# A change to a kernel

A Trainium2 kernel in raw Bass. Each change is traced through the code before it is run; then its result is given, and at the end why.

## The inputs

From the reference program:

~~~python
D_MODEL = 1024
BATCH = 1
SEQ = 1024
DEPTH = 1
DEC_BATCH = 8
DEC_SEQ = 4
PAST_LEN = 1024
PAGE_SIZE = 128
NSA_HEADS = 8
NSA_GROUPS = 2
NSA_HPG = NSA_HEADS // NSA_GROUPS
HEAD_DIM = 64
CMP_STRIDE = 16
CMP_LEN = 2 * CMP_STRIDE
CMP_HID = HEAD_DIM
SLC_BLOCK = 64
N_SEL = 16
WINDOW = 512
Q_BLOCK = 128
GLA_HEADS = 4
GLA_DK = 64
GLA_DV = 128
GLA_GATE_RANK = 16
GLA_TAU = 16.0
GLA_CHUNK = 64
D_FF = -(-8 * D_MODEL // (3 * 256)) * 256
EPS = 1e-6
NSA_Q = NSA_HEADS * HEAD_DIM
NSA_KV = 2 * NSA_GROUPS * HEAD_DIM
NSA_GATE = 3 * NSA_HEADS
GLA_QK = GLA_HEADS * GLA_DK
GLA_V = GLA_HEADS * GLA_DV
SPLIT_SIZES = (NSA_Q, NSA_KV, NSA_KV, NSA_KV, NSA_GATE, GLA_QK, GLA_QK, GLA_V, GLA_GATE_RANK, GLA_V, 2 * D_MODEL)
SPLIT_POINTS = tuple(int(s) for s in np.cumsum(SPLIT_SIZES)[:-1])
D_IN = sum(SPLIT_SIZES)
kernel_name = 'hybrid_nsa_gla_adaln_decoder_step'
~~~

The reference program's inputs, by name, type and shape:

~~~text
x_prompt: float32 [1, 1024, 1024]
x_sample: float32 [8, 4, 1024]
cache_cmp_kv: float32 [1, 80, 128, 2, 2, 64]
cache_slc_kv: float32 [1, 80, 128, 2, 2, 64]
state_win_kv: float32 [1, 8, 512, 2, 2, 64]
state_gla: float32 [1, 8, 4, 64, 128]
page_table: int32 [8, 8]
c_prompt: float32 [1, 1024]
c_sample: float32 [8, 1024]
w_ada: float32 [1, 1024, 6144]
b_ada: float32 [1, 6144]
g_pre_mix: float32 [1, 1024]
g_post_mix: float32 [1, 1024]
w_in: float32 [1, 1024, 4904]
cmp_w1_k: float32 [1, 2048, 64]
cmp_b1_k: float32 [1, 64]
cmp_w2_k: float32 [1, 64, 64]
cmp_pe_k: float32 [1, 32, 64]
cmp_w1_v: float32 [1, 2048, 64]
cmp_b1_v: float32 [1, 64]
cmp_w2_v: float32 [1, 64, 64]
cmp_pe_v: float32 [1, 32, 64]
w_gla_a2: float32 [1, 16, 256]
b_gla_a: float32 [1, 256]
gla_norm_g: float32 [1, 128]
w_nsa_o: float32 [1, 512, 1024]
w_gla_o: float32 [1, 512, 1024]
w_out: float32 [1, 1024, 1024]
g_pre_ffn: float32 [1, 1024]
g_post_ffn: float32 [1, 1024]
w_ff_gate: float32 [1, 1024, 2816]
w_ff_up: float32 [1, 1024, 2816]
w_ff_down: float32 [1, 2816, 1024]
~~~

## The kernel

This version passes the check below. Parts that the changes do not touch are left out, as marked.

~~~python
from contextlib import ExitStack
import numpy as np
import concourse.bacc as bacc
import concourse.bass as bass
from concourse import mybir
from concourse.bass_utils import run_bass_kernel_spmd
F32 = mybir.dt.float32
I32 = mybir.dt.int32
ALU = mybir.AluOpType
ACT = mybir.ActivationFunctionType
X = mybir.AxisListType.X
P = 128
D = 1024
KD = D // P
SEQ = 1024
QT = SEQ // P
NB = 8
DS = 4
ST = NB * DS
T = SEQ + ST
TT = QT + 1
# ... lines 22 to 26 left out
WIN = 512
HD = 64
HP = 4
GD = 2 * HD
# ... lines 31 to 37 left out
NCOND = 1 + NB
# ... lines 39 to 57 left out
Z_Q, Z_KC, Z_KS, Z_KW, Z_QG, Z_KG, Z_VC, Z_VS, Z_VW, Z_VG, ZU = 0, 4, 5, 6, 7, 9, 11, 12, 13, 14, 18
# ... lines 59 to 67 left out
        self.slots = raw
# ... lines 69 to 76 left out
def allocate(nc, ctx):
# ... lines 78 to 81 left out
    def sem(name):
        return nc.alloc_semaphore(name)
    m.sb, m.sem = sb, sem
    m.ps = ctx.enter_context(nc.psum_tensor("ps", [P, 8, 512], F32))
    m.ring = sb("ring", [P, SLOTS, KD, P])
# ... lines 87 to 89 left out
    at = [sum(sizes[:i]) for i in range(6)]
# ... lines 91 to 94 left out
    m.vtm = m.big[:, at[3]:at[4]].rearrange("p (i b c) -> p i b c", i=TT, b=2)
    m.work = m.big[:, at[4]:at[5]]
# ... lines 97 to 107 left out
    m.ident = sb("ident", [P, P])
# ... lines 109 to 116 left out
    m.cT = sb("conditions", [P, KD, 32])
    m.fold = sb("condition_fold", [P, NCOND])
    m.ada_rows = m.work[:, 3500:3756]
# ... lines 120 to 128 left out
    m.narrow = m.work[:, 3840:3840 + KD * 64].rearrange("p (k n) -> p k n", n=64)
    m.narrow_in = sem("narrow_columns_in")
    ogf = m.oglaT[:, :, :].rearrange("p a b -> p (a b)")
    m.B = [ogf[:, p * T:(p + 1) * T] for p in range(2)]
    m.past_in = [sem(f"past_in_buffer{b}") for b in range(4)]
    m.att_past = m.acc[:, 0:1024]
    m.att_win = m.work[:, 2816:3456]
    m.att_cvb = m.vgf[:, 4480:4608]
    m.att_cm = m.work[:, 3760:4272].rearrange("p (i n) -> p i n", n=64)
# ... lines 138 to 143 stand in the diff
def w_block(w, col, rows=D, n=P):
    return w.rearrange("(k p) n -> p k n", p=P)[:, :rows // P, col:col + n]
def dyn_block(w, unit):
    return w.rearrange("(k p) n -> p k n", p=P)[:, :, bass.ds(unit * P, P)]
def product(pe, out, w, rhs, first=True, last=True):
    nk = w.shape[1]
    for k in range(nk):
        ins = pe.matmul(out, w[:, k, :], rhs(k), start=first and k == 0, stop=last and k == nk - 1)
    return ins
def load_page(sp, m, I, cache, batch, j, out, done):
    page = sp.value_load(m.pt[0:1, bass.ds(batch * NPAGE + j, 1)], min_val=0, max_val=m.n_pool - 1)
# ... lines 155 to 179 stand in the diff
    dve.tensor_tensor(m.modT[:, a:b, :], m.modT[:, a:b, :], col(V_BADA + a, b - a), ALU.add).then_inc(step, 1)
    dve.wait_ge(step, 1)
# ... lines 182 to 190 left out
def load_first_layer(sp, w, to, g, done):
    r = slice(64 * g, 64 * g + 64)
    sp.dma_start(to[r, :, r], w[0].rearrange("(t d) h -> d t h", d=HD)).then_inc(done, 16)
# ... lines 194 to 207 left out
def stage_prepare(m, I, O):
    nc, ps = m.nc, m.ps
    xs = m.zT[:, 0:9, 0:D]
    rows = m.work[:, 0:P]
# ... lines 212 to 222 left out
    id0, rows_T, rows_out = m.sem("ident_ready"), m.sem("rows_transposed"), m.sem("row_columns_ready")
# ... lines 224 to 239 left out
    one = m.work[:, 900:901]
# ... lines 241 to 247 left out
    with nc.Block() as block:
        @block.sync
        def _(sp):
            sp.dma_start(m.pt[:, :], I["page_table"].rearrange("b j -> (b j)").unsqueeze(0)).then_inc(pt_in, 16)
            for r0, a, n in ((V_BADA, I["b_ada"], 48), (V_GPRE, I["g_pre_mix"], 8), (V_GPOST, I["g_post_mix"], 8),
                             (V_GPRE2, I["g_pre_ffn"], 8), (V_GPOST2, I["g_post_ffn"], 8)):
                sp.dma_start(rows[r0:r0 + n, :], a.rearrange("o (a b) -> (o a) b", b=P)).then_inc(vec_in, 16)
# ... lines 255 to 264 left out
            def pair(it, first):
# ... lines 266 to 280 left out
        def _(pool):
# ... lines 282 to 286 left out
            pool.affine_select(out=m.ident[:, :], in_=m.ident[:, :], compare_op=ALU.not_equal, fill=1.0, base=0,
                               pattern=[[-1, P]], channel_multiplier=1).then_inc(id0, 1)
# ... lines 289 to 308 left out
        def _(pe):
# ... lines 310 to 319 left out
            def turn(kv, it):
                first = kv == 0 and isinstance(it, int)
# ... lines 322 to 438 left out
        def _(dve):
# ... lines 440 to 472 left out
            def pair(it, first):
# ... lines 474 to 485 left out
            dve.wait_ge(sq_done, TT)
# ... lines 487 to 511 left out
def load_query_unit(sp, m, I, u, slot):
    for g in range(2):
        sp.dma_start(m.ring[:, slot, :, g * HD:(g + 1) * HD],
                     w_block(I["w_in"][0], C_Q + (4 * g + u) * HD, n=HD)).then_inc(m.w_in[slot], 16)
def stage_project(m, I, O):
    nc, ps = m.nc, m.ps
    NS = 4
    sgT = m.work[0:24, 0:T]
    kst = m.work[:, 1088:1088 + NS * 512].rearrange("p (b c n) -> p b c n", b=NS, c=4)
    made, right, left = m.sem("z_products"), m.sem("h_sums_for_z"), m.sem("z_weight_sums")
# ... lines 522 to 524 left out
    soft_step, lg_ok, cum_mm, b_ok = (m.sem("softplus_steps"), m.sem("log_gates_ready"), m.sem("log_gates_cumulated"),
                                      m.sem("cumulated_copied"))
    lg, soft = m.vgf[:, 0:2304], m.vgf[:, 2304:4608]
# ... lines 528 to 534 stand in the diff
    QU = 4
    PAIRS = ZU // 2
# ... lines 537 to 539 left out
    s_at = [[block4(m.work[:, 1088 + 1024 * i + 512 * x:1088 + 1024 * i + 512 * (x + 1)]) for x in range(2)]
            + [block4(m.acc[:, 512 * i:512 * (i + 1)])] for i in range(2)]
    sets = [Quarters(m, (2 * i, 2 * i + 1), s_at[i]) for i in range(2)]
# ... lines 543 to 545 left out
    og = m.oglaT[:, :, :].rearrange("p a b -> p (a b)")
    vt = m.vtm[:, :, :, :].rearrange("p i b c -> p (i b c)")
# ... lines 548 to 554 stand in the diff
    JOINS = ("c11", "u2", "u4", "u3", "c22", "c12", "c21")
    READ_LAST = {"P2": "c11", "P6": "u2", "P5": "c22", "P7": "u3", "P3": "c12", "P4": "c21"}
# ... lines 557 to 560 left out
    def stores(i):
        n = P if i < QT else ST
        def rows(name, half):
            if i < QT:
                a = O[name + "_p"][0, 0].rearrange("t a g d -> t (a g d)")
                first = i * P if name != "win" else i * P - (SEQ - WIN)
                return a[first:first + P, half * GD:(half + 1) * GD]
            a = O[name + "_s"][0].rearrange("b t a g d -> b t (a g d)")
            return a[:, WIN - DS:WIN, half * GD:(half + 1) * GD] if name == "win" else a[:, :, half * GD:(half + 1) * GD]
        if i < QT:
            both = O["cmp_p"][0, 0].rearrange("t a g d -> t a (g d)")[i * P:(i + 1) * P]
# ... lines 572 to 582 stand in the diff
            sp.dma_start(wa2[0:RANK, :], I["w_gla_a2"][0]).then_inc(a2_in, 16)
            sp.dma_start(wa2[RANK:RANK + 1, :], I["b_gla_a"]).then_inc(a2_in, 16)
            for u in range(1, PAIRS):
                if u >= 2:
                    sp.wait_ge(made, 7 * (u - 1))
                for x in range(2):
                    slot = sets[u % 2].slots[x]
                    if u < QU // 2:
# ... lines 591 to 603 stand in the diff
                           I["state_win_kv"][0].rearrange("b t a g d -> b t (a g d)")[:, DS:WIN]).then_inc(
                               win_copied, 16)
# ... lines 606 to 609 left out
            pool.memset(triS, 1.0 / 16).then_inc(tri_ok, 1)
            n = 2
            for ap, lo, hi in ((tri.rearrange("p (c t) -> p c t", c=2), [[64, 2], [1, 64]], [[-64, 2], [0, 64]]),
                               (triS.rearrange("p (c t) -> p c t", c=8), [[4, 8], [1, 4]], [[-4, 8], [0, 4]])):
                for pattern, mult in ((lo, -1), (hi, 1)):
                    pool.wait_ge(tri_ok, n)
# ... lines 616 to 621 stand in the diff
                pool.tensor_tensor(q.s1, q.a21, q.a22, ALU.add).then_inc(left, 1)
                pool.wait_ge(left, 4 * u + 1)
# ... lines 624 to 631 left out
        def _(pe):
# ... lines 633 to 649 left out
            def freed(u, x):
                n = place[u, x] - 4
                if n < 0:
                    if x in ("P2", "P6"):
                        pe.wait_ge(x_ok, 1)
                    if x == "P5":
                        pe.wait_ge(x_ok, 2)
                    return
                v, y = order[n]
                if y == "cum":
                    pe.wait_ge(b_ok, v + 1)
                elif y == "P1":
                    pe.wait_ge(copied, v + 1)
                else:
                    pe.wait_ge(joined, joined_at(v, READ_LAST[y]))
            def one(u, x, rows, cols):
# ... lines 666 to 668 left out
                ins.then_inc(made, 1)
            def cumulate(p):
# ... lines 671 to 675 left out
                ins.then_inc(cum_mm, 1)
            for u in range(PAIRS):
                q = sets[u % 2]
                for slot in q.slots:
                    pe.wait_ge(m.w_in[slot], 16 * (l0[slot] + 2 + u // 2))
# ... lines 681 to 692 left out
                one(u, "P4", q.a22, t4)
                if u < 2:
# ... lines 695 to 706 stand in the diff
                n = P if i < QT else ST
                tok = slice(i * P, i * P + n)
                if i >= 2:
                    pe.wait_ge(rows_act, i - 1)
                    pe.wait_ge(rows_dve, 2 * (i - 1))
                b = 3 * (i % 2)
                for c, t in enumerate((Z_KC, Z_KS, Z_KW, Z_VC)):
                    ins = pe.transpose(ps[0:n, b, c * P:(c + 1) * P], m.zT[:, t, tok], m.ident[:, :])
                ins.then_inc(tposed, 1)
                for c, t in enumerate((Z_VS, Z_VW)):
# ... lines 717 to 724 left out
        def _(act):
# ... lines 726 to 736 left out
            for u in range(PAIRS):
                b = 2 * bank(u, "P1")
                act.wait_ge(made, 7 * u + 1)
                act.activation(quarter(u, 1, 0), ps[:, b:b + 2, 0:NH], ACT.Copy).then_inc(copied, 1)
            for i in range(TT):
                n = P if i < QT else ST
                act.wait_ge(tposed, 3 * i + 1)
                if i >= NS:
                    act.wait_ge(rows_out[i % NS], stored[i - NS])
                act.activation(kst[0:n, i % NS], ps[0:n, 3 * (i % 2)].rearrange("p (c n) -> p c n", c=4),
                               ACT.Copy).then_inc(rows_act, 1)
        @block.vector
        def _(dve):
# ... lines 750 to 760 left out
            dve.tensor_copy(lg[:, 0:2048], ps[:, 0:4, :].rearrange("p a b -> p (a b)")).then_inc(x_ok, 1)
            dve.tensor_copy(lg[0:ST, 2048:2304], ps[0:ST, 4, 0:256]).then_inc(x_ok, 1)
# ... lines 763 to 771 left out
            def join(u, to, x, name):
                b = 2 * bank(u, name)
                dve.wait_ge(made, 7 * u + PRODUCTS.index(name) + 1)
                dve.tensor_tensor(to, x, ps[:, b:b + 2, 0:NH], ALU.add).then_inc(joined, 1)
            for u in range(PAIRS):
# ... lines 777 to 786 left out
                join(u, p, p, "P4")
                if u < 2:
# ... lines 789 to 798 stand in the diff
                dve.wait_ge(tposed, 3 * i + 2)
                if i < QT:
                    dve.tensor_copy(m.gates[:, i, :], ps[:, b + 1, 256:280])
                dve.tensor_copy(m.vtm[0:n, i], ps[0:n, b + 1, 0:256].rearrange("p (c n) -> p c n", c=2)).then_inc(
                    rows_dve, 1)
                dve.wait_ge(tposed, 3 * i + 3)
                dve.tensor_copy(m.vg[0:n, i], ps[0:n, b + 2, :].rearrange("p (c n) -> p c n", c=4)).then_inc(
                    rows_dve, 1)
    m.loads = [l0[s] + (6, 6, 5, 5, 0, 0)[s] for s in range(SLOTS)]
def keep(pool, done, ap, pattern, base, mult):
# ... lines 809 to 814 stand in the diff
    ogf = m.oglaT[:, :, :].rearrange("p a b -> p (a b)")
    W = m.work
    D2 = [tail[:, i * T:(i + 1) * T] for i in range(2)]
    S = tail[:, 0:17 * GDV].rearrange("p (c v) -> p c v", v=GDV)
    E2 = [tail[:, 2176 + i * T:2176 + (i + 1) * T] for i in range(2)]
    kl = tail[:, 4288:4288 + 2048].rearrange("p (i c k) -> p i c k", i=QT, c=2)
    sqb = [tail[:, 4288 + 512 * i:4288 + 512 * i + 512] for i in range(2)]
    S0 = E2[0][:, 0:NB * GDV].rearrange("p (b v) -> p b v", v=GDV)
    B = m.B
# ... lines 824 to 831 stand in the diff
    ss, ms, rec, rstd = (W[:, 64 * i:64 * i + TT * GH] for i in range(4))
    klB = kl[0:ST].rearrange("p i c k -> p (i c) k")[:, 0:NB, :]
    klS = W[0:ST, 2112:2112 + P]
    s0_in, gla_out = m.sem("sample_states_in"), m.sem("gla_states_stored")
    cst = m.sem("gla_masks_steps")
# ... lines 837 to 843 left out
    sq, nrm, nrm_own, oT, ow = (m.sem("gla_squares"), m.sem("gla_rstd"), m.sem("gla_norm_steps"), m.sem("gla_transposed"),
                           m.sem("gla_written"))
# ... lines 846 to 908 stand in the diff
                    ins = pe.transpose(ps[:, i // 4, (i % 4) * P:(i % 4 + 1) * P], k[:, i * P:(i + 1) * P], m.ident[:, :])
                ins.then_inc(kl_T, 1)
                pe.wait_ge(kl_done, 5 * p + 4)
                for j in range(2 * QT):
                    if j >= 4:
                        pe.wait_ge(s_done, 32 * p + 2 * (j - 4) + 2)
# ... lines 915 to 921 stand in the diff
                    for c, (a, b) in enumerate(((Kd, Qd), (Ko, Qo))):
# ... lines 923 to 927 left out
                def sums(i):
# ... lines 929 to 932 left out
                    for c in range(2):
                        for hh in range(2):
                            r = slice(64 * hh, 64 * hh + 64)
                            bank = 4 + 2 * (i % 2) + hh
# ... lines 937 to 975 left out
            for i in range(TT):
# ... lines 977 to 980 left out
                for h in range(GH):
                    ins = pe.transpose(ps[:, i % 4, h * P:h * P + n], m.vg[0:n, i, h, :], m.ident[0:n, 0:n])
# ... lines 983 to 1003 stand in the diff
                    for g in range(2):
# ... lines 1005 to 1010 stand in the diff
                n = P if i < QT else ST
# ... lines 1012 to 1015 left out
            act.wait_ge(nrm, TT + 2)
            act.activation(rstd, rec, ACT.Sqrt).then_inc(sq, 1)
            act.wait_ge(sq, TT + 1)
            for i in range(TT):
                n = P if i < QT else ST
                act.wait_ge(oT, i + 1)
                act.activation(m.oglaT[:, :, i * P:i * P + n], ps[:, i % 4, :].rearrange("p (h t) -> p h t", h=GH)[:, :, 0:n],
                               ACT.Copy, scale=m.vecT[:, V_GNORM:V_GNORM + 1]).then_inc(ow, 1)
        @block.vector
        def _(dve):
# ... lines 1026 to 1035 left out
            for p in range(2):
# ... lines 1037 to 1043 left out
                dve.tensor_scalar(D2[0], D2[0], -40.0, 40.0, ALU.max, ALU.min).then_inc(d_ready, 1)
                dve.tensor_tensor(blocks(D2[1], CH), blocks(b, CH), at(b, CH, 31), ALU.subtract).then_inc(d_ready, 1)
                dve.wait_ge(e_ready, 8 * p + 1)
                dve.scalar_tensor_tensor(out=Qd, in0=E2[0], scalar=GDK ** -0.5, in1=q, op0=ALU.mult,
                                         op1=ALU.mult).then_inc(m_done, 1)
                dve.wait_ge(e_ready, 8 * p + 2)
                dve.tensor_tensor(Kd, E2[1], k, ALU.mult).then_inc(m_done, 1)
                dve.tensor_tensor(blocks(D2[0], CH), at(b, CH, CH - 1), blocks(b, CH), ALU.subtract)
                chain(dve.tensor_tensor(blocks(D2[0], DS, SEQ, T), at(b, DS, DS - 1, SEQ, T), blocks(b, DS, SEQ, T),
                                        ALU.subtract))
                dve.sem_inc(d_ready, 1)
# ... lines 1055 to 1061 stand in the diff
                dve.tensor_tensor(half(Ko, 0), half(E2[1], 0), half(k, 0), ALU.mult).then_inc(m_done, 1)
                dve.wait_ge(m_done, 6 * p + 4)
                dve.wait_ge(e_ready, 8 * p + 5)
                dve.scalar_tensor_tensor(out=q, in0=E2[0], scalar=GDK ** -0.5, in1=q, op0=ALU.mult,
                                         op1=ALU.mult).then_inc(m_done, 1)
                dve.wait_ge(e_ready, 8 * p + 6)
                dve.tensor_tensor(k, E2[1], k, ALU.mult).then_inc(m_done, 1)
# ... lines 1069 to 1097 left out
                dve.tensor_tensor(amS.rearrange("p (h t) -> p h t", h=2),
                                  ps[0:ST, 1:3, 0:ST],
                                  mS.unsqueeze(1).to_broadcast([ST, 2, ST]), ALU.mult).then_inc(smp, 1)
                dve.tensor_copy(eiB.rearrange("p (b x) -> p b x", x=ST + DS)[:, :, 0:DS],
                                q[:, SEQ:T].rearrange("p (b s) -> p b s", s=DS)).then_inc(smp, 1)
# ... lines 1103 to 1120 left out
            dve.wait_ge(nrm, TT)
            dve.tensor_scalar(ms, ss, 1.0 / GDV, EPS, ALU.mult, ALU.add).then_inc(nrm, 1)
            dve.wait_ge(nrm, TT + 1)
            dve.reciprocal(rec, ms).then_inc(nrm, 1)
            dve.wait_ge(sq, TT + 1)
# ... lines 1126 to 1130 left out
def stage_compress(m, I, O):
    nc, ps = m.nc, m.ps
# ... lines 1133 to 1138 left out
    with nc.Block() as block:
# ... lines 1140 to 1172 left out
        def _(act):
            act.activation(kt[1].rearrange("p t n -> p n t"),
                           m.zT[:, Z_VC, 0:SEQ].rearrange("p (n t) -> p n t", t=CS), ACT.Copy).then_inc(kt_done, 1)
# ... lines 1176 to 1178 left out
        def _(dve):
            dve.wait_ge(kt_done, 1)
            dve.tensor_copy(kt[0].rearrange("p t n -> p n t"),
                            m.zT[:, Z_KC, 0:SEQ].rearrange("p (n t) -> p n t", t=CS)).then_inc(kt_done, 1)
# ... lines 1183 to 1189 left out
def stage_samples(m, I, O):
    nc, ps = m.nc, m.ps
    W, tail = m.work, m.tail
    RB = 2 * HP * DS
# ... lines 1194 to 1201 left out
    S = tail[:, 2048:3104]
# ... lines 1203 to 1215 left out
    on, gt = W[:, 2400:2528], W[:, 2528:2592]
# ... lines 1217 to 1232 left out
    win = I["state_win_kv"][0].rearrange("b (j p) a g d -> p b j (a g d)", p=P)
    KJ = [0, NPAGE, WIN // P]
    ada_used, mod_step = m.sem("modulation_units_used"), m.sem("rest_of_modulation_steps")
    ada_first = [m.sem(f"first_modulation_unit_in_slot{s}") for s in range(4)]
# ... lines 1237 to 1243 stand in the diff
        return q * 2 * BQ + (br - 1) * BQ + b
    with nc.Block() as block:
# ... lines 1246 to 1252 stand in the diff
                    for b in range(BQ):
                        for j in range(NPAGE):
                            load_page(sp, m, I, "cache_slc_kv", BQ * q + b, j, kv[b][:, j, :], kv_in[q][b])
                for b in range(BQ):
# ... lines 1257 to 1261 left out
                    sp.dma_start(kw[b % 2], win[:, n, :, 0:GD]).then_inc(k_in[b % 2], 16)
                    sp.dma_start(vw[:, b], win[:, n, :, GD:2 * GD]).then_inc(v_in, 16)
        @block.gpsimd
        def _(pool):
# ... lines 1266 to 1268 left out
            pool.iota(iota, [[1, 32]], base=0, channel_multiplier=0, allow_small_or_imprecise_dtypes=True).then_inc(c_pool, 1)
            pool.iota(ints[:, 0:1], [[0, 1]], base=0, channel_multiplier=1).then_inc(c_pool, 1)
            pool.iota(intf, [[1, P]], base=0, channel_multiplier=0).then_inc(c_pool, 1)
# ... lines 1272 to 1274 left out
            pool.affine_select(out=sel, in_=sel, compare_op=ALU.not_equal, fill=1.0, base=0,
                               pattern=[[-8, 3], [-1, HP], [-HP, 2], [0, HD]], channel_multiplier=1).then_inc(c_pool, 1)
            b16 = blk.rearrange("p (c t) -> p c t", t=16)
            keep(pool, None, b16, [[-16, 8], [0, 16]], 0, 1).then_inc(c_pool, 1)
# ... lines 1279 to 1288 stand in the diff
            def ada(n):
                for _ in range(n):
                    j = next(pairs)
                    if j:
                        pe.wait_ge(rows_ok, j)
                        ada_turn(pe, m)
                    for c in range(2):
                        if j < 2:
                            pe.wait_ge(ada_first[2 * j + c], 16)
                        else:
                            pe.wait_ge(ada_in[2 * (j % 2) + c], 16 * (j // 2))
                    ada_product(pe, m, j % 2).then_inc(ada_used, 2)
# ... lines 1301 to 1318 left out
            for r, (q, br) in enumerate(seq):
                rows = lambda b: slice(RB * b, RB * b + RB)
# ... lines 1321 to 1375 left out
                pe.transpose(ps[:, 2, 2 * P:3 * P], on, m.ident[:, :]).then_inc(oT, 1)
            pe.wait_ge(rows_ok, NA)
            ada_turn(pe, m).then_inc(turned_last, 1)
        @block.scalar
        def _(act):
            pairs = iter(range(NA))
            def ada(n):
                for _ in range(n):
# ... lines 1384 to 1390 stand in the diff
                    ada(ADA[seq[r - 1][1]][2])
                if br:
                    for b in range(BQ):
# ... lines 1394 to 1397 left out
                        act.activation(KT[n % 2][:, 0:512], ps[:, 3 + 2 * (n % 2), :], ACT.Copy).then_inc(kt_act, 1)
# ... lines 1399 to 1404 left out
                if br == 0:
                    act.activation(PT[0:63, 0, :], ps[0:63, 5, 0:P], ACT.Copy).then_inc(pt_act, 1)
                else:
                    act.activation(PT[:, 0:4, :], ps[:, 5, :].rearrange("p (j r) -> p j r", j=4), ACT.Copy).then_inc(pt_act, 1)
# ... lines 1409 to 1411 left out
            ada_keep(act, m, 48 - 2).then_inc(turned_last, 1)
        @block.vector
        def _(dve):
# ... lines 1415 to 1442 left out
            for r, (q, br) in enumerate(seq):
# ... lines 1444 to 1489 left out
                for g in range(2):
# ... lines 1491 to 1493 left out
                    to = m.osT[gr, :, toks].rearrange("p h (b t) -> p h b t", t=DS)
# ... lines 1495 to 1504 left out
def attention_constants(pool, m, done):
    past, win, cm = m.att_past, m.att_win, m.att_cm
# ... lines 1507 to 1509 left out
    for ap, pattern, base, mult in ((past[:, 1024 - P:1024], [[-1, P]], 0, 1), (win[:, 0:P], [[1, P]], -1, -1),
                                    (win[:, 4 * P:5 * P], [[-1, P]], 0, 1), (cm, [[P, QT], [-CS, 64]], 1 - CL, 1)):
        pool.affine_select(out=ap, in_=ap, compare_op=ALU.is_ge, fill=NEG, base=base, pattern=pattern,
                           channel_multiplier=mult).then_inc(done, 1)
def stage_attention(m, I, O):
    nc, ps = m.nc, m.ps
    W, tail, vgf = m.work, m.tail, m.vgf
# ... lines 1517 to 1571 left out
    for p, (y, _) in enumerate(pieces):
        of_item.setdefault(y, []).append(p)
    def group(y):
# ... lines 1575 to 1597 left out
    freed = {}
    held_by = {0: None, 1: None}
    for y in scored:
        freed[y] = {held_by[s] for s in halves[y]} - {None}
# ... lines 1602 to 1604 left out
    with nc.Block() as block:
# ... lines 1606 to 1638 left out
        def _(pe):
# ... lines 1640 to 1682 left out
            def value(p):
# ... lines 1684 to 1865 left out
def stage_merge(m, I, O):
    nc, ps = m.nc, m.ps
# ... lines 1868 to 1883 left out
    made, right, left = m.sem("merge_products"), m.sem("h_sums"), m.sem("gate_weight_sums")
# ... lines 1885 to 1891 left out
    def joined_at(g, name, it=None):
# ... lines 1893 to 2113 left out
def stage_mix(m, I, O):
    nc, ps = m.nc, m.ps
# ... lines 2116 to 2124 left out
    x_in, summed, bank = m.sem("x_rows_in"), m.sem("mix_tile_summed"), [m.sem(f"mix_bank_free{b}") for b in range(6)]
# ... lines 2126 to 2307 left out
def stage_ffn_up(m, I, O):
    nc, ps = m.nc, m.ps
    l0 = m.loads
    quarter = lambda a: a.rearrange("p (k n) -> p k n", n=P)
    sets = [Quarters(m, (4, 5), (m.ring[:, 3, 0:4, :], quarter(m.acc[:, 0:512]), m.ring[:, 3, 4:8, :])),
# ... lines 2313 to 2320 left out
    two = lambda a: a.rearrange("p (n t) -> p n t", t=NH)
# ... lines 2322 to 2325 left out
    made, right, left = m.sem("seven_products"), m.sem("token_sums"), m.sem("weight_sums")
# ... lines 2327 to 2333 left out
    with nc.Block() as block:
        @block.sync
        def _(sp):
# ... lines 2337 to 2340 left out
            with sp.Fori(1, KF // 2) as it:
                for hh in range(2):
                    sp.wait_ge(made, it * 14 + (7 * hh - 7))
                    for c, w in enumerate(("w_ff_gate", "w_ff_up")):
                        slot = sets[hh].slots[c]
# ... lines 2346 to 2462 left out
DOWN_K = (4, 4, 3)
DOWN_SLOTS = (4, 0)
STEPS = [(s, u, c) for s in range(2) for u in range(KD // 2) for c in range(3)]
def load_down(sp, m, I, i):
    _, u, c = STEPS[i]
    slot = DOWN_SLOTS[i % 2]
    k = 2 * DOWN_K[c]
    v = I["w_ff_down"][0].rearrange("(k p) n -> p k n", p=P)[:, DOWN_ROWS[c]:DOWN_ROWS[c] + k, 2 * P * u:2 * P * (u + 1)]
    to = m.ring[:, slot:slot + 2].rearrange("p s k n -> p (s k n)").rearrange("p (k n) -> p k n", n=2 * P)
    sp.dma_start(to[:, 0:k], v).then_inc(m.w_in[slot], 16)
class Down:
    def __init__(self, m, i, sums):
        s, u, c = STEPS[i]
        slot, h = DOWN_SLOTS[i % 2], DOWN_K[c]
# ... lines 2477 to 2489 left out
def stage_ffn_down(m, I, O):
    nc, ps = m.nc, m.ps
# ... lines 2492 to 2499 left out
    rows = [m.products[:, T + D * i:T + D * (i + 1)] for i in range(4)]
    steps = [Down(m, i, sums[i % 2]) for i in range(len(STEPS))]
    N_STEP, N_SUM = len(STEPS), 2 * KD // 2
# ... lines 2503 to 2507 left out
    def bank(n, j):
        return (j - n) % 8
    made, left, right = m.sem("down_products"), m.sem("down_weight_sums"), m.sem("hidden_sums")
# ... lines 2511 to 2519 left out
    stored = [m.sem(f"y_stored{i}") for i in range(4)]
# ... lines 2521 to 2528 left out
    with nc.Block() as block:
# ... lines 2530 to 2562 left out
        def _(pe):
            for i, (s, u, c) in enumerate(STEPS):
                q, n, h = steps[i], i // 3, DOWN_K[c]
                slot, r = DOWN_SLOTS[i % 2], 4 * (3 * s + c)
# ... lines 2567 to 2571 left out
                def freed(e, count):
                    if c == 0 and n >= 1:
                        pe.wait_ge(e, count)
# ... lines 2575 to 2609 left out
        def _(act):
            def squares(n, x):
                s, unit = n // (N_SUM // 2), 2 * (n % (N_SUM // 2)) + x
# ... lines 2613 to 2635 left out
        def _(dve):
# ... lines 2637 to 2652 left out
            def weights(i):
                q, slot = steps[i], DOWN_SLOTS[i % 2]
# ... lines 2655 to 2730 left out
def build(nc, I, O, probe=None, upto=len(STAGES)):
# ... lines 2732 to 2739 left out
def kernel(**inputs):
    nc = bacc.Bacc("TRN2", target_bir_lowering=False, num_devices=1)
    arrays, I, O = {}, {}, {}
# ... lines 2743 to 2745 left out
        I[name] = nc.dram_tensor("in_" + name, a.shape, mybir.dt.from_np(a.dtype), kind="ExternalInput").ap()
    for name, shape in OUTS:
        O[name] = nc.dram_tensor("out_" + name, shape, F32, kind="ExternalOutput").ap()
# ... lines 2749 to 2751 left out
~~~

## The check

Each version is built for the chip and then run in the instruction-level simulator with its race detector on. The run must end, and the outputs must be finite and agree with the reference within bounds. A version can fail by a data race, a semaphore race, a deadlock, NaN or inf, wrong values, a read of memory that it has not written, or a refusal by the build. The simulator fills memory that was never written with NaN and refuses most reads of bytes that still belong to an earlier tile. The race detector takes semaphore waits and drains, with what follows from them, as order. Queue order serves between TensorE's matmuls and transposes, except in the row-tile case below; on another engine it does not order a compute instruction's write after an earlier compute instruction's read, whatever the distance. It also counts as data races, when nothing orders them, two engines on one PSUM bank and 32-partition quadrant, reads included; two matmuls from different row tiles of one tiling mode into one bank and quadrant; and two Pool instructions in which different Q7 cores both read or both write the same 16 partitions, the cores being counted from each operand's start partition. A wait on an engine's compute instruction covers its earlier compute instructions. Most reads of SBUF or PSUM bytes last written under another tensor's name are refused, padding included.

## Change 1, to the kernel above

~~~diff
--- before.py
+++ after.py
@@ -138,6 +138,11 @@
     m.hold = z[:, Z_QG * T:Z_QG * T + 1536]
     m.w_in = [sem(f"weights_in_slot{i}") for i in range(SLOTS)]
     m.w_used = sem("weight_units_used")
+    m.rows_out = [sem(f"rows_of_buffer{b}_stored") for b in range(4)]
+    m.mid_rows = m.work[:, 3592:3848]
+    m.mid_in = [sem(f"middle_modulation_units_in_slot{s}") for s in range(4)]
+    m.mask_pair = m.work[:, 3264:3520].rearrange("p (k t) -> p k t", k=2)
+    m.mask_new, m.batch_mask = m.work[0:ST, 3520:3552], m.work[0:ST, 3584:3592]
     m.loads = [0] * SLOTS
     m.used = 0
     return m
@@ -155,25 +160,28 @@
     src = I[cache][0].rearrange("n t a g d -> n t (a g d)")[bass.ds(page, 1)]
     sp.dma_start(out, src.rearrange("o t c -> t (o c)")).then_inc(done, 16)
 EARLY = 16
-LATER = 48 - EARLY
+MIDDLE = 24
+FIRST_LATE = EARLY + MIDDLE
+LATER = 48 - FIRST_LATE
 def load_ada_unit(e, m, I, unit, slot, done):
     e.dma_start(m.ring[:, slot], dyn_block(I["w_ada"][0], unit)).then_inc(done, 16)
-def ada_product(pe, m, pair, k0=0):
+def ada_product(pe, m, pair, bank=7):
     for k in range(KD):
         q = 32 * (k % 4)
-        ins = pe.matmul(m.ps[q:q + 32, 7, 0:2 * P], m.cT[:, k, :], m.ring[:, 2 * pair:2 * pair + 2, k, :],
+        ins = pe.matmul(m.ps[q:q + 32, bank, 0:2 * P], m.cT[:, k, :], m.ring[:, 2 * pair:2 * pair + 2, k, :],
                         start=k < 4, stop=k >= KD - 4)
     return ins
-def ada_turn(pe, m):
+def ada_turn(pe, m, bank=7, rows=None):
+    rows = m.ada_rows if rows is None else rows
     for c in range(2):
-        ins = pe.matmul(m.ps[:, 7, 256 + c * NCOND:256 + (c + 1) * NCOND], m.ada_rows[:, c * P:(c + 1) * P], m.fold[:, :],
+        ins = pe.matmul(m.ps[:, bank, 256 + c * NCOND:256 + (c + 1) * NCOND], rows[:, c * P:(c + 1) * P], m.fold[:, :],
                         start=True, stop=True)
     return ins
-def ada_keep(act, m, unit):
+def ada_keep(act, m, unit, bank=7):
     return act.activation(m.modT[:, bass.ds(unit, 2), :],
-                          m.ps[:, 7, 256:256 + 2 * NCOND].rearrange("p (u c) -> p u c", c=NCOND), ACT.Copy)
-def ada_rows(act, m):
-    return act.activation(m.ada_rows[:, :], m.ps[:, 7, 0:2 * P], ACT.Copy)
+                          m.ps[:, bank, 256:256 + 2 * NCOND].rearrange("p (u c) -> p u c", c=NCOND), ACT.Copy)
+def ada_rows(act, m, bank=7, rows=None):
+    return act.activation(m.ada_rows[:, :] if rows is None else rows, m.ps[:, bank, 0:2 * P], ACT.Copy)
 def modulation(m, dve, a, b, step):
     def col(v, n=8):
         return m.vecT[:, v:v + n].unsqueeze(2).to_broadcast([P, n, NCOND])
@@ -528,7 +536,7 @@
     tri, triS, wa2 = m.work[:, 3136:3264], m.work[0:ST, 3264:3296], m.work[0:RANK + 1, 3300:3556]
     ones_set = m.sem("gate_ones_set")
     tposed, rows_act, rows_dve = m.sem("z_tiles_transposed"), m.sem("rows_by_act"), m.sem("rows_by_dve")
-    rows_out = [m.sem(f"rows_of_buffer{b}_stored") for b in range(NS)]
+    rows_out, masks = m.rows_out, m.sem("recurrence_masks")
     win_copied = m.sem("window_rows_copied")
     w_in = I["w_in"][0]
     l0 = m.loads
@@ -548,7 +556,7 @@
     t1, t2, t4 = [a.rearrange("p (k t) -> p k t", t=HALF) for a in (og[:, W4:2 * W4], vt[:, 0:W4], soft[:, 0:W4])]
     t3 = b12
     PRODUCTS = ("P1", "P2", "P6", "P5", "P7", "P3", "P4")
-    order = [(u, x) for u in range(PAIRS) for x in PRODUCTS + (("cum",) if u < 2 else ())] + [(PAIRS, "cum")]
+    order = [(u, x) for u in range(PAIRS) for x in PRODUCTS + (("cum",) if u < 3 else ())]
     place = {x: n for n, x in enumerate(order)}
     def bank(u, x):
         return (place[u, x] + 3) % 4
@@ -572,11 +580,12 @@
             out = [(both, kst[:, i % NS, 0:4:3])]
         else:
             out = [(rows("cmp", 0), kst[0:n, i % NS, 0]), (rows("cmp", 1), kst[0:n, i % NS, 3])]
-        out += [(rows("slc", 0), kst[0:n, i % NS, 1]), (rows("slc", 1), m.vtm[0:n, i, 0, :])]
+        out += [(rows("slc", 0), kst[0:n, i % NS, 1])]
         if i >= QT - WIN // P:
-            out += [(rows("win", 0), kst[0:n, i % NS, 2]), (rows("win", 1), m.vtm[0:n, i, 1, :])]
+            out += [(rows("win", 0), kst[0:n, i % NS, 2])]
         return out
     stored = [16 * sum(len(stores(j)) for j in range(i % NS, i + 1, NS)) for i in range(TT)]
+    m.rows_stored = [stored[max(range(b, TT, NS))] for b in range(NS)]
     with nc.Block() as block:
         @block.sync
         def _(sp):
@@ -591,13 +600,15 @@
                         load_query_unit(sp, m, I, 2 * u + x, slot)
                     else:
                         sp.dma_start(m.ring[:, slot], w_block(w_in, cols[2 * u + x - QU])).then_inc(m.w_in[slot], 16)
+            for x in (1, 0):
+                sp.wait_ge(made, 7 * (PAIRS - x))
+                for c in range(2):
+                    slot = sets[(PAIRS - 1 - x) % 2].slots[c]
+                    load_ada_unit(sp, m, I, EARLY + slot, slot, m.mid_in[slot])
             for i in range(TT):
                 sp.wait_ge(rows_act, i + 1)
-                sp.wait_ge(rows_dve, 2 * i + 2)
                 for to, src in stores(i):
                     sp.dma_start(to, src).then_inc(rows_out[i % NS], 16)
-            for i in range(TT - NS, TT):
-                sp.wait_ge(rows_out[i % NS], stored[i])
         @block.gpsimd
         def _(pool):
             pool.dma_start(O["win_s"][0].rearrange("b t a g d -> b t (a g d)")[:, 0:WIN - DS],
@@ -616,6 +627,9 @@
                     keep(pool, tri_ok, ap, pattern, 0, mult).then_inc(tri_ok, 1)
                     n += 1
             for u in range(PAIRS):
+                if u == 4:
+                    pool.wait_ge(b_ok, 3)
+                    recurrence_masks(pool, m, masks)
                 q = sets[u % 2]
                 for slot in q.slots:
                     pool.wait_ge(m.w_in[slot], 16 * (l0[slot] + 2 + u // 2))
@@ -695,12 +709,13 @@
                     pe.wait_ge(lg_ok, 2)
                     pe.wait_ge(tri_ok, 6)
                     cumulate(u)
-            freed(PAIRS, "cum")
-            b = 2 * bank(PAIRS, "cum")
-            for p in range(2):
-                ins = pe.matmul(ps[:, b, p * ST:(p + 1) * ST], lg[0:ST, QT * 256 + p * P:QT * 256 + (p + 1) * P], triS,
-                                start=True, stop=True)
-            ins.then_inc(cum_mm, 1)
+                if u == 2:
+                    freed(u, "cum")
+                    b = 2 * bank(u, "cum")
+                    for p in range(2):
+                        ins = pe.matmul(ps[:, b, p * ST:(p + 1) * ST], lg[0:ST, QT * 256 + p * P:QT * 256 + (p + 1) * P],
+                                        triS, start=True, stop=True)
+                    ins.then_inc(cum_mm, 1)
             pe.wait_ge(joined, 7 * PAIRS)
             pe.wait_ge(b_ok, 3)
             for i in range(TT):
@@ -789,10 +804,11 @@
                     b = 2 * bank(u, "cum")
                     dve.wait_ge(cum_mm, u + 1)
                     dve.tensor_copy(m.B[u][:, 0:SEQ], ps[:, b:b + 2, :].rearrange("p a b -> p (a b)")).then_inc(b_ok, 1)
-            dve.wait_ge(cum_mm, 3)
-            for q in range(2):
-                ins = dve.tensor_copy(m.B[q][:, SEQ:T], ps[:, 2 * bank(PAIRS, "cum"), q * ST:(q + 1) * ST])
-            ins.then_inc(b_ok, 1)
+                if u == 2:
+                    dve.wait_ge(cum_mm, 3)
+                    for q in range(2):
+                        ins = dve.tensor_copy(m.B[q][:, SEQ:T], ps[:, 2 * bank(u, "cum"), q * ST:(q + 1) * ST])
+                    ins.then_inc(b_ok, 1)
             for i in range(TT):
                 n = P if i < QT else ST
                 b = 3 * (i % 2)
@@ -809,6 +825,32 @@
     ins = pool.affine_select(out=ap, in_=ap, compare_op=ALU.is_ge, fill=0.0, base=base, pattern=pattern,
                              channel_multiplier=mult)
     return ins
+def recurrence_masks(pool, m, cst):
+    M12, mS, bm = m.mask_pair, m.mask_new, m.batch_mask
+    m1 = M12[:, 0, :]
+    m2 = M12[:, 1, :].rearrange("p (c h t) -> p c h t", c=2, h=2)
+    n = 0
+    for ins in (pool.memset(M12, 0.0), pool.memset(mS, 1.0), pool.memset(bm, 1.0)):
+        ins.then_inc(cst, 1)
+        n += 1
+    pool.wait_ge(cst, n)
+    pool.memset(m1, 1.0).then_inc(cst, 1)
+    pool.memset(m2[:, :, 1, :], 1.0).then_inc(cst, 1)
+    n += 2
+    pool.wait_ge(cst, n)
+    first = [(m1.rearrange("p (c t) -> p c t", c=4), [[32, 4], [1, 32]], 0, -1),
+             (m2[:, :, 1, :], [[-64, 2], [0, 32]], 0, 1),
+             (mS.rearrange("p (c t) -> p c t", c=8), [[4, 8], [1, 4]], 0, -1),
+             (bm, [[-4, 8]], 0, 1)]
+    second = [(m1.rearrange("p (c t) -> p c t", c=4), [[-32, 4], [0, 32]], 0, 1),
+              (m2[:, :, 1, :], [[64, 2], [0, 32]], 31, -1),
+              (mS.rearrange("p (c t) -> p c t", c=8), [[-4, 8], [0, 4]], 0, 1),
+              (bm, [[4, 8]], 3, -1)]
+    for group in (first, second):
+        for ap, pattern, base, mult in group:
+            keep(pool, cst, ap, pattern, base, mult).then_inc(cst, 1)
+            n += 1
+        pool.wait_ge(cst, n)
 def stage_gla(m, I, O):
     nc, ps = m.nc, m.ps
     tail = m.zT[:, Z_TAIL:ZU, :].rearrange("p a b -> p (a b)")
@@ -824,8 +866,7 @@
     Qd, Kd = ogf[:, 2 * T:3 * T], ogf[:, 3 * T:4 * T]
     Qo, Ko = W[:, 0:T], W[:, T:2 * T]
     am = W[:, 2112:2112 + 1024].rearrange("p (b x) -> p b x", b=2)
-    M12 = W[:, 3264:3520].rearrange("p (k t) -> p k t", k=2)
-    mS, bm = W[0:ST, 3520:3552], W[0:ST, 3584:3592]
+    M12, mS, bm = m.mask_pair, m.mask_new, m.batch_mask
     eiB = W[:, 3848:3848 + 288]
     amS = W[0:ST, 4136:4200]
     decay = W[:, 4200:4224]
@@ -846,63 +887,82 @@
     scaled = m.sem("gla_scaled")
     w1_zero, w1_in = m.sem("first_layer_zeroed"), m.sem("first_layer_in")
     w1k = first_layer_in_ring(m)
+    ada_used, ada_row, ada_kept = (m.sem("middle_modulation_used"), m.sem("middle_modulation_rows"),
+                                   m.sem("middle_modulation_kept"))
+    values_out = m.sem("value_rows_stored")
+    MB, NM = 2, MIDDLE // 2
+    START, STATES = (4, 4), (5, 11)
+    assert NM == sum(START) + 2 * len(STATES)
     with nc.Block() as block:
         @block.sync
         def _(sp):
-            sp.wait_ge(w1_zero, 2)
-            for g in range(2):
-                load_first_layer(sp, I["cmp_w1_k"], w1k, g, w1_in)
-            sp.wait_ge(w1_in, 32)
+            def units(*pairs):
+                for j in pairs:
+                    sp.wait_ge(ada_used, j - 1)
+                    for c in range(2):
+                        slot = 2 * (j % 2) + c
+                        load_ada_unit(sp, m, I, EARLY + 2 * j + c, slot, m.mid_in[slot])
+            units(2, 3)
+            v = m.vtm[:, 0:QT, 0, :]
+            sp.dma_start(O["slc_p"][0, 0].rearrange("(i p) a g d -> p i (a g d)", p=P)[:, :, GD:2 * GD], v).then_inc(
+                values_out, 16)
+            v = m.vtm[:, QT - WIN // P:QT, 1, :]
+            sp.dma_start(O["win_p"][0, 0].rearrange("(i p) a g d -> p i (a g d)", p=P)[:, :, GD:2 * GD], v).then_inc(
+                values_out, 16)
+            for x, name in enumerate(("slc_s", "win_s")):
+                to = O[name][0].rearrange("b t a g d -> b t (a g d)")
+                to = to[:, WIN - DS:WIN, GD:2 * GD] if name == "win_s" else to[:, :, GD:2 * GD]
+                sp.dma_start(to, m.vtm[0:ST, QT, x, :]).then_inc(values_out, 16)
+            units(4, 5)
             for p in range(2):
                 sp.wait_ge(m_done, 6 * p + 6)
                 sp.dma_start(S0, I["state_gla"][0].rearrange("b (q h) k v -> q (h k) b v", q=2)[p]).then_inc(s0_in, 16)
+                if p == 0:
+                    units(6, 7)
                 sp.wait_ge(s_done, (p + 1) * 32)
                 sp.dma_start(O["gla_p"][0, 0].rearrange("(q h) k v -> q (h k) v", q=2)[p], S[:, 16, :]).then_inc(
                     gla_out, 16)
+                if p:
+                    sp.wait_ge(w1_zero, 2)
+                    for g in range(2):
+                        load_first_layer(sp, I["cmp_w1_k"], w1k, g, w1_in)
                 sp.wait_ge(smp, p * 8 + 8)
                 sp.dma_start(O["gla_s"][0].rearrange("b (q h) k v -> q (h k) b v", q=2)[p], S0).then_inc(gla_out, 16)
+                if p == 0:
+                    units(8, 9, 10, 11)
             sp.wait_ge(gla_out, 64)
+            sp.wait_ge(w1_in, 32)
+            sp.wait_ge(values_out, 64)
         @block.gpsimd
         def _(pool):
-            for g in range(2):
-                pool.memset(w1k[64 * g:64 * g + 64, :, 64 - 64 * g:128 - 64 * g], 0.0).then_inc(w1_zero, 1)
-            pool.wait_ge(w1_zero, 2)
-            m1 = M12[:, 0, :]
-            m2 = M12[:, 1, :].rearrange("p (c h t) -> p c h t", c=2, h=2)
-            n = 0
-            for ins in (pool.memset(M12, 0.0), pool.memset(mS, 1.0), pool.memset(bm, 1.0)):
-                ins.then_inc(cst, 1)
-                n += 1
-            pool.wait_ge(cst, n)
-            pool.memset(m1, 1.0).then_inc(cst, 1)
-            pool.memset(m2[:, :, 1, :], 1.0).then_inc(cst, 1)
-            n += 2
-            pool.wait_ge(cst, n)
-            first = [(m1.rearrange("p (c t) -> p c t", c=4), [[32, 4], [1, 32]], 0, -1),
-                     (m2[:, :, 1, :], [[-64, 2], [0, 32]], 0, 1),
-                     (mS.rearrange("p (c t) -> p c t", c=8), [[4, 8], [1, 4]], 0, -1),
-                     (bm, [[-4, 8]], 0, 1)]
-            second = [(m1.rearrange("p (c t) -> p c t", c=4), [[-32, 4], [0, 32]], 0, 1),
-                      (m2[:, :, 1, :], [[64, 2], [0, 32]], 31, -1),
-                      (mS.rearrange("p (c t) -> p c t", c=8), [[-4, 8], [0, 4]], 0, 1),
-                      (bm, [[4, 8]], 3, -1)]
-            for group in (first, second):
-                for ap, pattern, base, mult in group:
-                    keep(pool, cst, ap, pattern, base, mult).then_inc(cst, 1)
-                    n += 1
-                pool.wait_ge(cst, n)
             pool.memset(Qo[:, 0:SEQ].rearrange("p (c h t) -> p c h t", h=2, t=32)[:, :, 0, :], 0.0).then_inc(cst, 1)
+            pool.memset(eiB, 0.0).then_inc(cst, 1)
+            for done, value in zip(m.rows_out, m.rows_stored):
+                pool.wait_ge(done, value)
             pool.memset(Ko[:, 0:SEQ].rearrange("p (c h t) -> p c h t", h=2, t=32)[:, :, 1, :], 0.0).then_inc(cst, 1)
-            pool.memset(eiB, 0.0).then_inc(cst, 1)
-            pool.wait_ge(cst, 16)
+            pool.wait_ge(cst, 3)
             for p in range(2):
                 if p:
                     pool.wait_ge(smp, 8)
                 pool.memset(kl[0:64, :, 1, :], 0.0).then_inc(zeroed, 1)
                 pool.memset(kl[64:128, :, 0, :], 0.0).then_inc(zeroed, 1)
+            pool.wait_ge(ada_used, NM)
+            for g in range(2):
+                pool.memset(w1k[64 * g:64 * g + 64, :, 64 - 64 * g:128 - 64 * g], 0.0).then_inc(w1_zero, 1)
         @block.tensor
         def _(pe):
+            pairs = iter(range(NM))
+            def ada(n):
+                for _ in range(n):
+                    j = next(pairs)
+                    if j:
+                        pe.wait_ge(ada_row, j)
+                        ada_turn(pe, m, MB, m.mid_rows)
+                    for c in range(2):
+                        pe.wait_ge(m.mid_in[2 * (j % 2) + c], 16 * (j // 2 + 1))
+                    ada_product(pe, m, j % 2, MB).then_inc(ada_used, 1)
             for p in range(2):
+                ada(START[p])
                 q, k = m.zT[:, Z_QG + p, :], m.zT[:, Z_KG + p, :]
                 pe.wait_ge(m_done, 6 * p + 6)
                 for i in range(QT):
@@ -915,7 +975,14 @@
                     pe.matmul(ps[:, 4 + j % 4, 0:256], kl[:, j // 2, j % 2, :],
                               m.vg[:, j // 2, 2 * p:2 * p + 2, :].rearrange("p h v -> p (h v)"),
                               start=True, stop=True).then_inc(kv_mm, 1)
-                    pe.matmul(ps[:, 3, 0:P], m.ident[:, :], m.ident[:, :], start=True, stop=True)
+                    if j in STATES:
+                        ada(1)
+                    else:
+                        pe.matmul(ps[:, 3, 0:P], m.ident[:, :], m.ident[:, :], start=True, stop=True)
+                pe.wait_ge(ada_row, (p + 1) * NM // 2)
+                if p:
+                    ada_turn(pe, m, MB, m.mid_rows).then_inc(ada_used, 1)
+                    pe.wait_ge(ada_kept, NM)
                 pe.wait_ge(s_done, 32 * p + 32)
                 def scores(i):
                     tok = slice(i * P, (i + 1) * P)
@@ -983,21 +1050,33 @@
                 ins.then_inc(oT, 1)
         @block.scalar
         def _(act):
+            pairs = iter(range(NM))
+            def ada(n):
+                for _ in range(n):
+                    j = next(pairs)
+                    act.wait_ge(ada_used, j + 1)
+                    if j:
+                        ada_keep(act, m, EARLY + 2 * j - 2, MB).then_inc(ada_kept, 1)
+                    ada_rows(act, m, MB, m.mid_rows).then_inc(ada_row, 1)
             for p in range(2):
                 half = lambda a, h: a[:, 0:SEQ].rearrange("p (c h t) -> p c h t", h=2, t=32)[:, :, h, :]
-                for dr, md, out, inp, sign in (
+                rows_after = {1: 1, 3: 1, 5: 2}
+                for x, (dr, md, out, inp, sign) in enumerate((
                         (3 * p + 1, 6 * p, E2[0], D2[0], 1.0), (3 * p + 1, 6 * p, E2[1], D2[0], -1.0),
                         (3 * p + 2, 6 * p + 1, half(E2[0], 1), half(D2[1], 1), 1.0),
                         (3 * p + 2, 6 * p + 2, half(E2[1], 0), half(D2[1], 0), -1.0),
-                        (3 * p + 2, 6 * p + 3, E2[0], B[p], 1.0), (3 * p + 3, 6 * p + 4, E2[1], D2[0], 1.0)):
+                        (3 * p + 2, 6 * p + 3, E2[0], B[p], 1.0), (3 * p + 3, 6 * p + 4, E2[1], D2[0], 1.0))):
                     act.wait_ge(d_ready, dr)
                     if md:
                         act.wait_ge(m_done, md)
                     act.activation(out, inp, ACT.Exp, scale=sign).then_inc(e_ready, 1)
+                    if x < 5:
+                        ada(rows_after.get(x, 0))
                 act.activation(decay[:, 0:16], B[p][:, 0:SEQ].rearrange("p (c t) -> p c t", t=CH)[:, :, CH - 1],
                                ACT.Exp).then_inc(e_ready, 1)
                 act.activation(decay[:, 16:24], B[p][:, SEQ:T].rearrange("p (c t) -> p c t", t=DS)[:, :, DS - 1],
                                ACT.Exp).then_inc(e_ready, 1)
+                ada(rows_after[5])
                 act.wait_ge(kl_T, p + 1)
                 act.wait_ge(zeroed, 2 * p + 2)
                 for c in range(2):
@@ -1005,6 +1084,10 @@
                         r = slice(64 * c, 64 * c + 64)
                         act.activation(kl[r, 4 * g:4 * g + 4, c, :], ps[r, g, :].rearrange("p (i k) -> p i k", i=4),
                                        ACT.Copy).then_inc(kl_done, 1)
+                ada(len(STATES))
+                if p:
+                    act.wait_ge(ada_used, NM + 1)
+                    ada_keep(act, m, EARLY + 2 * NM - 2, MB).then_inc(ada_kept, 1)
                 act.wait_ge(smp, 8 * p + 8)
                 act.sem_inc(kl_done, 1)
             for i in range(TT):
@@ -1055,7 +1138,7 @@
                 half = lambda a, h: a[:, 0:SEQ].rearrange("p (c h t) -> p c h t", h=2, t=32)[:, :, h, :]
                 dve.wait_ge(e_ready, 8 * p + 3)
                 if p == 0:
-                    dve.wait_ge(cst, 16)
+                    dve.wait_ge(cst, 3)
                 dve.scalar_tensor_tensor(out=half(Qo, 1), in0=half(E2[0], 1), scalar=GDK ** -0.5, in1=half(q, 1),
                                          op0=ALU.mult, op1=ALU.mult).then_inc(m_done, 1)
                 dve.wait_ge(e_ready, 8 * p + 4)
@@ -1237,7 +1320,7 @@
     ada_in = [m.sem(f"later_modulation_units_in_slot{s}") for s in range(4)]
     att_ok = m.sem("attention_constants")
     rows_ok, turned_last = m.sem("rest_of_modulation_rows"), m.sem("rest_of_modulation_turned")
-    ADA = [[1, 0, 1], [1, 1, 1], [1, 1, 1]]
+    ADA = [[1, 0, 0], [0, 1, 0], [0, 0, 0]]
     NA = LATER // 2
     assert NQ * sum(map(sum, ADA)) == NA
     def kn(q, br, b):
@@ -1246,7 +1329,7 @@
         @block.sync
         def _(sp):
             for s in range(4):
-                load_ada_unit(sp, m, I, EARLY + s, s, ada_first[s])
+                load_ada_unit(sp, m, I, FIRST_LATE + s, s, ada_first[s])
             for q in range(NQ):
                 if q:
                     sp.wait_ge(pv, 3 * (q - 1) + 2)
@@ -1279,10 +1362,9 @@
             pool.wait_ge(c_pool, 10)
             keep(pool, None, b16, [[16, 8], [0, 16]], 15, -1).then_inc(c_pool, 1)
             attention_constants(pool, m, att_ok)
-            with pool.Fori(1, LATER // 4) as it:
-                for s in range(4):
-                    pool.wait_ge(ada_used, it * 4 + (s - 3))
-                    load_ada_unit(pool, m, I, it * 4 + (EARLY + s), s, ada_in[s])
+            for s in range(4):
+                pool.wait_ge(ada_used, s + 1)
+                load_ada_unit(pool, m, I, FIRST_LATE + 4 + s, s, ada_in[s])
         @block.tensor
         def _(pe):
             pairs = iter(range(NA))
@@ -1384,7 +1466,7 @@
                     j = next(pairs)
                     act.wait_ge(ada_used, 2 * j + 2)
                     if j:
-                        ada_keep(act, m, EARLY + 2 * j - 2)
+                        ada_keep(act, m, FIRST_LATE + 2 * j - 2)
                     ada_rows(act, m).then_inc(rows_ok, 1)
             for r, (q, br) in enumerate(seq):
                 if r:
~~~

### Trace

1. Hunks in order.
- allocate: adds persistent `rows_out`, `mid_in` and `mid_rows` (work 3592:3848), and names the masks (work 3264:3520, 3520:3552, 3584:3592).
- ada helpers: gain bank and rows arguments; MIDDLE=24, LATER=8.
- stage_project: the sample cumulation moves from the end to u==2. `order` changes, value-row stores leave, middle units load into ring slots 0-3, the final store waits go, and the pool builds masks at u==4.
- stage_gla: gets twelve unit pairs in bank 2, value stores, later first-layer zeroing and load, and cst 16→3.
- stage_samples: ADA shrinks and the loader loop becomes four loads.

2. PSUM order in project. `order` now has 8 entries for each of u=0,1,2, so (2,"cum") is place 23. Its bank number is (23+3)%4=2, PSUM bank 4. `freed` looks at place 19, (2,"P5"), and waits for the join of c22. Place 27, the next user of that pair, finds `y == "cum"` with v=2 and waits `b_ok` 3. DVE raises it after `dve.wait_ge(cum_mm, 3)`, behind the u=2 joins. Counts 1, 2, 3 agree. PE has already waited `lg_ok` 2 and `tri_ok` 6 at u<2. The two matmuls start in disjoint columns and neither accumulates, so bit clearing is harmless. The tail transposes follow `joined` 63 and `b_ok` 3.

3. Does writing the masks at u==4 hit live bytes? M12 and mS cover triS (3264:3296) and wa2 (3300:3556). triS is last read by the u==2 cumulation, and wa2 by gate matmuls that must precede it, since lg feeds it. `pool.wait_ge(b_ok, 3)` follows DVE's wait on cum_mm 3, which covers earlier PE work. kst and s_at end at 3136. b_ok 3 needs pool sums only through u=2, already issued, so there is no cycle. Mask increments are 3+2+4+4=13, each group followed by a wait on its count.

4. Middle loads. x=1 waits made 56 and takes sets[7%2=1], slots 2,3; x=0 waits made 63 and takes slots 0,1. All products of those slots' last pair are finished, and weight sums feed those products. Units are 16+slot, so pair 0 is 16,17 and pair 1 is 18,19. They complete on `mid_in`, waited for by PE in gla.

5. Store accounting. `stored` is recomputed from `len(stores(j))`, so Act's reuse wait follows the shorter list. `stores` now reads only kst, covered by rows_act. The dropped rows_dve wait belonged to vtm rows. Those move to gla: slc_p (128,8,128), win_p (128,4,128) and two sample stores; 4*16=64 matches `values_out` 64. DVE's vtm copies are finished before the next block.

6. Stores may still be reading kst (work 1088:3136) in gla. Ko is 1056:2112 and am/klS start at 2112. Qo's memset stays in 0:1024 and eiB is at 3848, both clear. Pool waits all four `m.rows_out` totals (last tiles 8, 5, 6, 7) before the Ko memset, the third cst increment. DVE waits cst 3 before Qo, Ko and the later am work. The printed Act writes go to E2, kl, decay and mid_rows. That closes the overlap on the printed lines.

7. Protocol of the middle pairs: 4+4+2*2=12=NM.
- j=0: PE waits mid_in 16, product to bank 2, ada_used 1. Act waits 1 and copies rows, ada_row 1.
- j=1: PE waits ada_row 1, turns, and multiplies from slots 2,3.
- j=2: SP waited ada_used 1; PE waits mid_in 32.
- j=6: SP waited ada_used 5, PE waits mid_in 64.
- j=11: SP waited 10, PE waits mid_in 96.
Keeps number 11 plus the last one, 12, and the last turn makes ada_used 13, which Act awaits. The product's start clears no open group: the turn is complete in itself, and the product's four groups, `q = 32 * (k % 4)`, each lie in their own 32-partition quadrant.

8. Deadlock? Act at p=0 runs pair 0 after x=1, pair 1 after x=3, and pairs 2,3 after the decays. PE's first four pairs need ada_row 3 at most before its m_done wait, and Act's pair 3 needs ada_used 4, issued before that wait. State j=5 (pair 4) needs ada_row 4, available. State j=11 (pair 5) needs ada_row 5, given after the kl copies, whose kl_T and zeroed waits are already met. SP's units(6,7) need ada_used 5 and 6, before s_done 32. Units 8-11 need ada_used 7-10, reached in PE's second START. Act's x=5 there depends on DVE steps, not on the p=1 S0 load, and the p=0 state store is issued before units 8-11. No cycle.

9. Bank 2 against other work. kl transposes use banks 0,1, states 4-7 and the dummy matmul 3. Scores and the sample pair ps[0:ST,1:3] use bank 2, so PE first waits ada_row 6, or ada_row 12 and ada_kept 12. Going into p=1, the turn of pair 5 is issued before the m_done 12 wait. Could DVE still read bank 2 from p=0? The amS read feeds a later sample product, so it should be awaited. The last sample state products are in omitted lines, and their banks and waits cannot be checked. No printed line shows a conflict.

10. Ring and mid_rows. w1k's memset now waits ada_used 12, after every middle product; SP loads w1 after w1_zero 2 and waits w1_in 32 at the end. mid_rows 3592:3848 sits exactly between bm and eiB. Act rewrites it only after ada_used proves the preceding turn complete.

11. Samples. LATER=8, NA=4; the table sums to 2, so NQ=2, which the old values (8 and 16) also imply. Units 40-43 load first. The pool waits ada_used 1..4 and loads 44..47. Products add 2, so slots 0,1 open after pair 0 and slots 2,3 after pair 1. PE waits ada_in 16 for j=2,3. Act keeps 40, 42, 44, then 46. The table is read by PE and Act alike.

12. Nine more semaphores are allocated; the total cannot be formed from the printed lines. New operands are legal: Act and PE on PSUM, pool on SBUF only.

13. Weighing. No printed line gives a certain fault. The riskiest printed access is the Ko memset over kst rows still being stored, closed by `pool.wait_ge(done, value)` over `m.rows_stored`. The residual risk is bank 2 at the start of p=1, resting on omitted sample lines. The forecast is a pass; a PSUM race would be the first alternative.

Verdict before the run: it passes the check (chance of passing: 75 in 100).

### Result

The version passed the check. It also gave the right result on a Trainium2 chip.

## Why change 1 passed

A near version failed with a data race:

~~~text
RaceCondition: Serialization hazard (Pool instruction with Q7 core 4 writing SBUF partitions 64-79 then Pool instruction with Q7 core 0 writing SBUF partitions 64-79): the earlier instruction is Pool instruction #109 and engine Pool is only synchronized with Pool instructions through #106 when the current instruction issues; two Q7 cores both reading, or both writing, the same 16 SBUF partitions at the same time can corrupt data and hang the Pool engine (seen on trn2 hardware). Make the Pool engine wait for the earlier instruction's completion before it issues the current one.
Earlier instruction:
[cut]
~~~

From that version to this one:

~~~diff
--- before.py
+++ after.py
@@ -941,4 +941,5 @@
                 pool.wait_ge(done, value)
             pool.memset(Ko[:, 0:SEQ].rearrange("p (c h t) -> p c h t", h=2, t=32)[:, :, 1, :], 0.0).then_inc(cst, 1)
+            pool.wait_ge(cst, 3)
             for p in range(2):
                 if p:
~~~

The place most easily broken is the Pool queue in `stage_gla`. `pool.memset(Ko...)` covers all 128 partitions from start 0, so core 4 writes 64-79. The next memsets clear `kl`, and `kl[64:128, :, 0, :]` starts at partition 64. Counted from that start, core 0 writes 64-79. The bytes differ, but two Q7 cores write the same 16 partitions.

`pool.wait_ge(cst, 3)` follows the Ko memset and keeps them apart: `cst` reaches 3 only when the `Qo`, `eiB` and `Ko` memsets are complete. The near version lacks just this line. Its message reports core 4, then core 0, writing 64-79, with instruction #109 earlier and Pool synchronized only through #106. #109 is likely the Ko memset; the later operand was cut, likely `kl[64:128]`. DVE's own `cst` wait orders DVE, not Pool's next issue.

The deciding rule, that Pool must wait for completion when different cores both read, or both write, a 16-partition group, comes from the message. The Trainium skill says that consecutive Pool instructions are no barrier between cores. Later pairs hold: for p=1 `pool.wait_ge(smp, 8)` stands before the memsets, and the `w1k` halves use the same start partitions as the `kl` halves.

The trace in hindsight. The forecast was right, but the real risk was not examined. Step 6 credited `cst` 3 to DVE alone and never took up Pool's own wait or the start at partition 64. Steps 7, 8 and 11 recount correctly and support the middle and late modulation pairs.

Step 6 is false where it says "the printed Act writes go to E2, kl, decay and mid_rows": `ada_keep` also writes `m.modT`, the `Sqrt` writes `rstd`, which starts at work column 192, and the last loop writes `m.oglaT`. None of them overlaps the stored rows.

Step 9's "so it should be awaited" was a guess about left-out lines. The pass settles that doubt for the simulator, and step 12's semaphore total for the build.

To carry over. When Pool memsets are moved or their waits renumbered, compare start partitions with those of all earlier Pool instructions that nothing orders yet, not only the neighbouring one: a full-height write followed by one starting at partition 64 needs a Pool wait on completion or an explicit Pool drain between them, even where the bytes are disjoint.
